# A change to a kernel

A Trainium2 kernel in Tile. Each change is traced through the code before it is run; then its result is given, and at the end why.

## The inputs

From the reference program:

~~~python
D_MODEL = 1024
BATCH = 1
SEQ = 1024
DEPTH = 1
PLE_DIM = 256
HEAD_DIM = 64
ATTN_WIDTH = D_MODEL // 2
ATTN_HEADS = ATTN_WIDTH // HEAD_DIM
SSM_WIDTH = D_MODEL - ATTN_WIDTH
SSM_GROUP = 16
SSM_GROUPS = SSM_WIDTH // SSM_GROUP
SSM_STATE = 64
MIX_WIDTH = ATTN_WIDTH + SSM_WIDTH
IN_WIDTH = 4 * ATTN_WIDTH + 2 * SSM_WIDTH
DILATED_CONFIGS = ((128, 1), (512, 4), (2048, 16))
BLOCK_Q = 128
EPS = 1e-6
DT_MIN = 1e-3
DT_MAX = 1e-1
kernel_name = "hymba_s5_longnet_hybrid"
_drawn_inputs = setup_inputs
def setup_inputs(seed: int = 0) -> dict:
    key = jax.random.key(seed)
    ks = jax.random.split(key, 24)
    f32 = jnp.float32
    nrm = lambda k, shape, scale: jax.random.normal(k, shape, f32) * scale
    x = nrm(ks[0], (BATCH, SEQ, D_MODEL), 1.0)
    p = nrm(ks[1], (DEPTH, BATCH, SEQ, PLE_DIM), 1.0)
    mix_norm = 1.0 + nrm(ks[2], (DEPTH, D_MODEL), 0.02)
    w_in = nrm(ks[3], (DEPTH, D_MODEL, IN_WIDTH), D_MODEL ** -0.5)
    q_norm = 1.0 + nrm(ks[4], (DEPTH, HEAD_DIM), 0.02)
    k_norm = 1.0 + nrm(ks[5], (DEPTH, HEAD_DIM), 0.02)
    n_idx = jnp.arange(SSM_STATE, dtype=f32)
    lambda_re = -0.5 + nrm(ks[6], (DEPTH, SSM_GROUPS, SSM_STATE), 0.01)
    lambda_im = math.pi * n_idx + nrm(ks[7], (DEPTH, SSM_GROUPS, SSM_STATE), 0.01)
    log_dt = jax.random.uniform(ks[8], (DEPTH, SSM_GROUPS), f32, math.log(DT_MIN), math.log(DT_MAX))
    b_re = nrm(ks[9], (DEPTH, SSM_GROUPS, SSM_STATE, SSM_GROUP), (2.0 * SSM_GROUP) ** -0.5)
    b_im = nrm(ks[10], (DEPTH, SSM_GROUPS, SSM_STATE, SSM_GROUP), (2.0 * SSM_GROUP) ** -0.5)
    c_re = nrm(ks[11], (DEPTH, SSM_GROUPS, SSM_GROUP, SSM_STATE), (2.0 * SSM_STATE) ** -0.5)
    c_im = nrm(ks[12], (DEPTH, SSM_GROUPS, SSM_GROUP, SSM_STATE), (2.0 * SSM_STATE) ** -0.5)
    d_skip = nrm(ks[13], (DEPTH, SSM_WIDTH), 1.0)
    w_glu = nrm(ks[14], (DEPTH, SSM_WIDTH, SSM_WIDTH), SSM_WIDTH ** -0.5)
    b_glu = nrm(ks[15], (DEPTH, SSM_WIDTH), 0.02)
    w_out = nrm(ks[16], (DEPTH, MIX_WIDTH, D_MODEL), MIX_WIDTH ** -0.5)
    ple_norm = 1.0 + nrm(ks[17], (DEPTH, D_MODEL), 0.02)
    w_ple_gate = nrm(ks[18], (DEPTH, D_MODEL, D_MODEL), D_MODEL ** -0.5)
    w_ple_proj = nrm(ks[19], (DEPTH, PLE_DIM, D_MODEL), PLE_DIM ** -0.5)
    return {"x": x, "p": p, "mix_norm": mix_norm, "w_in": w_in, "q_norm": q_norm,
            "k_norm": k_norm, "lambda_re": lambda_re, "lambda_im": lambda_im, "log_dt": log_dt,
            "b_re": b_re, "b_im": b_im, "c_re": c_re, "c_im": c_im, "d_skip": d_skip,
            "w_glu": w_glu, "b_glu": b_glu, "w_out": w_out, "ple_norm": ple_norm,
            "w_ple_gate": w_ple_gate, "w_ple_proj": w_ple_proj}
def setup_inputs(seed=0):
    import zlib
    import numpy as np
    out = dict(_drawn_inputs(seed))
    spreads = {}
    factors = {'mix_norm': 8.0,
     'q_norm': 8.0,
     'k_norm': 8.0,
     'lambda_re': 64.0,
     'lambda_im': 60.088,
     'log_dt': 60.4,
     'b_re': 64.0,
     'b_im': 64.0,
     'c_re': 64.0,
     'c_im': 64.0,
     'b_glu': 39.639,
     'ple_norm': 64.0,
     'p': 2.9,
     'w_ple_gate': 4.34,
     'w_ple_proj': 2.901}
    for name, (base, spread) in spreads.items():
        noise = np.random.default_rng([zlib.crc32(name.encode()), seed]).standard_normal(out[name].shape)
        drawn = base * np.exp(spread * noise) if base else spread * noise
        out[name] = __import__('jax').numpy.asarray(drawn.astype(out[name].dtype))
    for name, factor in factors.items():
        out[name] = (out[name] * factor).astype(out[name].dtype)
    return out
~~~

## The kernel

This version passes the check below. Parts that the changes do not touch are left out, as marked.

~~~python
import math
from contextlib import ExitStack
import numpy as np
import concourse.bass as bass
import concourse.tile as tile
from concourse import mybir
from concourse._compat import with_exitstack
F32 = mybir.dt.float32
F32R = mybir.dt.float32r
F16 = mybir.dt.float16
I32 = mybir.dt.int32
AF = mybir.ActivationFunctionType
OP = mybir.AluOpType
AX = mybir.AxisListType
BANKS = {"big": 2, "s": 3, "t": 2, "pv": 1}
PSUM = bass.MemoryType.PSUM
DRAM = bass.MemoryType.DRAM
AHEAD = 3000
WARM = 5
XA = 1
MX = "S"
GL = "QV"
GLA = "Q"
UE = "QV"
SB2 = "QQQQQQQV"
GA = 1
GB = ("big", "s", "big", "s")
LASTC = ((0, 512), (512, 768), (768, 1024))
FP = 1000
FRP = 1000
RY = "V"
F7 = "s"
HOLD = (0, 1, 4, 5)
BO = (0, 1, 2, 3, 4, 5, 6, 7)
NA = (0, 1)
YP = (1000, 1000)
SE = "VVVVVQV"
XC = 512
RAW = (3, 2)
LE = ["Q"] * 3 + ["QV"] * 5
HE = ["V"] * 3 + ["AV"] * 5
EY = "QVQVQVQV"
LG = "QV"
LO = {"s": "QV", "a": "QV"}
LP = {"s": 3000, "a": 3000}
EM = "VVVV"
EG = "QQQQ"
EA = "QQ"
ATT = 300
GS = (1, 1, 1, 1, 1, 0, 0, 0)
VS = (1, 1, 1, 1, 1, 1, 1, 1)
VB = ("big", "big", "t", "big", "big", "big", "big", "big")
QB = ("big", "s", "big", "s")
VG = ((0, 1), (2,), (3,), (4,), (5,), (6,), (7,))
OS = (2,) * 8 + (3,) * 8
PB = {"prb": (2, 2), "hl": (2, 2), "pt": (3, 2)}
SB = (2, 1, 1, 1, 4, 4, 4, 6)
P = 128
S = 1024
D = 1024
KT = 8
NB = 8
H = 8
G = 32
EPS = 1e-6
MAGIC = 12582912.0
PI3 = (3.140625, 9.67502593994140625e-4, 1.509957990978376432e-7)
LN2 = (0.693359375, -2.12194440e-4)
EXPC = (1.9875691500e-4, 1.3981999507e-3, 8.3334519073e-3, 4.1665795894e-2, 1.6666665459e-1, 5.0000001201e-1)
SINC = (-2.3818232621796236e-08, 2.752090403416347e-06, -0.00019840767713571623, 0.008333330181173016,
        -0.16666666597353905)
COSC = (1.9899310115715143e-09, -2.7524251492344324e-07, 2.480103449754998e-05, -0.001388888420340662,
        0.04166666648348895, -0.49999999997601074)
MULT = (1, 128, 8, 2, 256, 16, 4, 512, 32, 8, 64)
@with_exitstack
def hybrid_layer(ctx: ExitStack, tc: tile.TileContext, a: dict, dbg=None):
    nc = tc.nc
    V, A, Q = nc.vector, nc.scalar, nc.gpsimd
    class T:
        held = False
        @staticmethod
        def matmul(*args, **kw):
            i = nc.tensor.matmul(*args, **kw)
            if T.held:
                tc.keep_in_program_order(i)
        @staticmethod
        def transpose(*args, **kw):
            i = nc.tensor.transpose(*args, **kw)
            if T.held:
                tc.keep_in_program_order(i)
    E = {"Q": Q, "V": V}
    cp = ctx.enter_context(tc.tile_pool(name="cp", bufs=1))
    ps = ctx.enter_context(tc.tile_pool(name="ps", bufs=2, space=PSUM))
    dr = ctx.enter_context(tc.tile_pool(name="dr", bufs=1, space=DRAM))
    def bank(tag, name, shape=(P, 512)):
        return ps.tile(list(shape), F32, tag=tag, name=name, bufs=BANKS[tag])
    def const(name, shape, src):
        t = cp.tile(list(shape), F32, name=name)
        nc.sync.dma_start(t, src)
        return t
    def bcast_rows(ap, n):
        return ap.unsqueeze(0).to_broadcast([P, n])
    u_s = dr.tile([4, 8, P, P], F32, name="u_s")
    k_s = dr.tile([512, 240], F32, name="k_s")
    sg_s = dr.tile([512, S], F32, name="sg_s")
    sa_s = dr.tile([NB, P, 512], F32, name="sa_s")
    yg_s = dr.tile([512, S], F32, name="yg_s")
    h_s = dr.tile([D, S], F32, name="h_s")
    def mm3(o, lh, ll, rh, rl, first, last):
        T.matmul(o, lh, rh, start=first, stop=False)
        T.matmul(o, lh, rl, start=False, stop=False)
        T.matmul(o, ll, rh, start=False, stop=last)
    def rsqrt(pool, v, shape, tag, steps=3):
        y = pool.tile(list(shape), I32, tag=tag + "y", name=tag + "y")
        t = pool.tile(list(shape), F32, tag=tag + "t", name=tag + "t")
        V.tensor_scalar(y, v.bitcast(I32), 1, None, op0=OP.logical_shift_right)
        V.tensor_scalar(y, y, -1.0, float(0x5F3759DF), op0=OP.mult, op1=OP.add)
        f = y.bitcast(F32)
        for _ in range(steps):
            V.tensor_tensor(t, f, f, op=OP.mult)
            V.scalar_tensor_tensor(t, t, -0.5, v, op0=OP.mult, op1=OP.mult)
            V.scalar_tensor_tensor(f, t, 1.5, f, op0=OP.add, op1=OP.mult)
        return f
    ident = cp.tile([P, P], F32, name="ident")
    wp = ctx.enter_context(tc.tile_pool(name="wp", bufs=4, side="right"))
    rp = ctx.enter_context(tc.tile_pool(name="rp", bufs=2, side="right"))
    ph1 = ExitStack()
    rawp = [ph1.enter_context(tc.tile_pool(name="raw1", bufs=RAW[0], side="right"))]
    xp = ph1.enter_context(tc.tile_pool(name="xp", bufs=1, side="right"))
    mixn = xp.tile([P, KT], F32, name="mixn")
    MQ = {"Q": Q, "A": A, "S": nc.sync}
    ones = cp.tile([P, 1], F32, name="ones")
    warm = cp.tile([P, 1], F32, name="warm")
    with tc.high_priority(offset=2 * AHEAD):
        V.memset(ones, 1.0)
        A.activation(warm, ones, AF.Square)
        MQ[MX].dma_start(mixn, a["mix_norm"])
        wt_ = bank("t", "warm", (P, 256))
        for _ in range(WARM):
            T.matmul(wt_, ones.to_broadcast([P, P]), ones.to_broadcast([P, 256]), start=True, stop=True)
    sp = ExitStack()
    s1 = sp.enter_context(tc.tile_pool(name="s1", bufs=1))
    wbp = sp.enter_context(tc.tile_pool(name="wbp", bufs=2))
    def load_w(pool, src, k, c0, tagp="w", gain=None, nbuf=8, lo="QV", pri=AHEAD):
        with tc.high_priority(offset=pri):
            return load_w_(pool, src, k, c0, tagp, gain, nbuf, lo)
    def load_w_(pool, src, k, c0, tagp, gain, nbuf, lo_on):
        raw = rawp[0].tile([P, 512], F32, tag="wr", name=f"{tagp}r{k}_{c0}")
        nc.sync.dma_start(raw, src[k * P:(k + 1) * P, c0:c0 + 512])
        th, tl = ("pg", "pg") if tagp == "pg" else (tagp + "h", tagp + "l")
        hi = pool.tile([P, 512], F32R, tag=th, name=f"{tagp}h{k}_{c0}", bufs=nbuf)
        lo = pool.tile([P, 512], F32R, tag=tl, name=f"{tagp}l{k}_{c0}", bufs=nbuf)
        if gain is None:
            A.activation(hi, raw, AF.Copy)
            E[lo_on[k % len(lo_on)]].tensor_tensor(lo, raw, hi.bitcast(F32), op=OP.subtract)
        else:
            A.activation(hi, raw, AF.Copy, scale=gain)
            V.scalar_tensor_tensor(lo, raw, gain, hi.bitcast(F32), op0=OP.mult, op1=OP.subtract)
        return hi, lo
    xps = [ph1.enter_context(tc.tile_pool(name=f"x{k}", bufs=1, side="right")) for k in range(KT)]
    xh = [xps[k].tile([P, S], F32R, name=f"xh{k}") for k in range(KT)]
    xl = [xps[k].tile([P, S], F32R, name=f"xl{k}") for k in range(KT)]
    rrp = ExitStack()
    rr = rrp.enter_context(tc.tile_pool(name="rr", bufs=1, side="right"))
    rrow = rr.tile([P, S], F32, name="rrow")
    xrp = ExitStack()
    xq = xrp.enter_context(tc.tile_pool(name="xq", bufs=1, side="right"))
    ss = xq.tile([P, S], F32, name="ss")
    col = cp.tile([P, 3 * NB], F32, name="col")
    rcol, rsq_, vcol = col[:, 0:NB], col[:, NB:2 * NB], col[:, 2 * NB:3 * NB]
    def stats_cols(ss, name, out_col):
        t = bank("t", name + "c", (P, NB))
        for b in range(NB):
            T.matmul(t[:, b:b + 1], ss[:, b * P:(b + 1) * P], ones, start=True, stop=True)
        V.tensor_scalar(vcol, t, 1.0 / D, EPS, op0=OP.mult, op1=OP.add)
        r = rsqrt(cp, vcol, [P, NB], "rs")
        V.tensor_copy(out_col, r)
    def stats_rows(name, out_col, out_row):
        for n in range(2):
            m = bank("t", f"{name}r{n}")
            for b in range(4):
                T.matmul(m[:, b * P:(b + 1) * P], out_col[:, 4 * n + b:4 * n + b + 1].to_broadcast([P, P]),
                         ident, start=True, stop=True)
            V.tensor_copy(out_row[:, n * 512:(n + 1) * 512], m)
    wu = []
    acc = [bank(("big", "big", "s", "s", "s", "pv")[j], f"u{j}") for j in range(6)]
    for k in range(KT):
        xr = xq.tile([P, S], F32, tag="xr", name=f"xr{k}", bufs=4)
        with tc.high_priority(offset=AHEAD):
            nc.sync.dma_start(xr[:, 0:XC], a["x"][k * P:(k + 1) * P, 0:XC])
        wu.append(load_w(wp, a["w_in"], k, 2048))
        if XC < S:
            with tc.high_priority(offset=AHEAD):
                nc.sync.dma_start(xr[:, XC:], a["x"][k * P:(k + 1) * P, XC:])
        if k == 0:
            nc.sync.dma_start(ident, a["ident"])
        for n in range(2):
            c = slice(n * 512, (n + 1) * 512)
            with tc.high_priority(offset=AHEAD if k < XA else 0):
                A.activation(xh[k][:, c], xr[:, c], AF.Copy, scale=mixn[:, k:k + 1])
                V.scalar_tensor_tensor(xl[k][:, c], xr[:, c], mixn[:, k:k + 1], xh[k].bitcast(F32)[:, c],
                                       op0=OP.mult, op1=OP.subtract)
        for j in range(6):
            f, n = divmod(j, 2)
            c = slice(n * 512, (n + 1) * 512)
            mm3(acc[j], wu[k][0][:, f * P:(f + 1) * P], wu[k][1][:, f * P:(f + 1) * P],
                xh[k][:, c], xl[k][:, c], k == 0, k == KT - 1)
        if k == 0:
            A.activation(ss, xr, AF.Square)
        else:
            A.activation(xr, xr, AF.Square)
            (Q if k % 2 else V).tensor_tensor(ss, ss, xr, op=OP.add)
    uraw = [xq.tile([P, S], F32, tag="xr", name=f"uraw{f}", bufs=4) for f in range(4)]
    with tc.high_priority(offset=AHEAD):
        for j in range(6):
            A.activation(uraw[j // 2][:, (j % 2) * 512:(j % 2 + 1) * 512], acc[j], AF.Copy)
    acc = [bank("big", f"u{j}") for j in (6, 7)]
    for k in range(KT):
        for n in range(2):
            mm3(acc[n], wu[k][0][:, 3 * P:], wu[k][1][:, 3 * P:], xh[k][:, n * 512:(n + 1) * 512],
                xl[k][:, n * 512:(n + 1) * 512], k == 0, k == KT - 1)
    with tc.high_priority(offset=AHEAD):
        for n in range(2):
            A.activation(uraw[3][:, n * 512:(n + 1) * 512], acc[n], AF.Copy)
    with tc.high_priority(offset=AHEAD):
        stats_cols(ss, "st1", rcol)
        V.tensor_tensor(rsq_, rcol, rcol, op=OP.mult)
    def feat_tile(w, f, n, tag, name):
        o = bank(tag, name)
        c = slice(n * 512, (n + 1) * 512)
        for k in range(KT):
            mm3(o, w[k][0][:, f * P:(f + 1) * P], w[k][1][:, f * P:(f + 1) * P],
                xh[k][:, c], xl[k][:, c], k == 0, k == KT - 1)
        return o
    def ev(name, shape=(P, 512)):
        return rp.tile(list(shape), F32, tag="ev", name=name, bufs=4)
    def wa(name, shape, dt=F32):
        return rp.tile(list(shape), dt, tag="wa", name=name, bufs=2)
    def wb(name, shape, dt=F32):
        return wbp.tile(list(shape), dt, tag="wb", name=name, bufs=2)
    def tok_tiles(w, bs, names, tag):
        os_ = [bank(tag, name) for name in names]
        for k in range(KT):
            for o, b in zip(os_, bs):
                c = slice(b * P, (b + 1) * P)
                mm3(o, xh[k][:, c], xl[k][:, c], w[k][0], w[k][1], k == 0, k == KT - 1)
        return os_
    def gates():
        w = [load_w(wp, a["w_in"], k, 1536, lo=GLA) for k in range(KT)]
        for bs in ((0, 1), (2,), (3,), (4,), (5,), (6,), (7,)):
            for b, o in zip(bs, tok_tiles(w, bs, [f"ga{b}" for b in bs], "big")):
                gt_ = ev(f"gate_a{b}")
# ... lines 253 to 269 left out
    def gate_out():
        gt_, f, n = gated.pop(0)
        A.activation(gt_, gt_, AF.Silu)
        A.dma_start(sg_s[f * P:(f + 1) * P, n * 512:(n + 1) * 512], gt_)
    gates_ = gates()
    def fill(n=1):
        for _ in range(n):
            next(gates_, None)
    T.held = True
    fill()
    stats_rows("st1", rcol, rrow)
    def p16(name):
        return s1.tile([P, G, 16], F32, tag="p16", name=name, bufs=9)
    def par(name, shape, src):
        t = p16(name) if len(shape) == 3 else s1.tile(list(shape), F32, name=name)
        for hf in range(2):
            nc.sync.dma_start(t[hf * 64:(hf + 1) * 64], src)
        return t
    lre = par("lre", [P, G], a["lambda_re"])
    lim = par("lim", [P, G], a["lambda_im"])
    ldt = s1.tile([P, G], F32, name="ldt")
# ... lines 291 to 295 left out
    dsk = s1.tile([P, 4], F32, name="dsk")
    nc.sync.dma_start(dsk, a["d_skip"])
    eye16 = s1.tile([P, 16], F32, name="eye16")
    nc.sync.dma_start(eye16, a["eye16"])
    sgn = s1.tile([P, 1], F32, name="sgn")
    V.memset(sgn[0:64], 1.0)
    V.memset(sgn[64:128], -1.0)
    mvec = s1.tile([P, 11], F32, name="mvec")
    for i_, m in enumerate(MULT):
        Q.memset(mvec[:, i_:i_ + 1], float(m))
    pa, pb = (s1.tile([P, 34, G], F32, name=n) for n in ("pa", "pb"))
# ... lines 307 to 314 left out
    def tmp(shape=(P, G), dt=F32, tag=None, bufs=12):
        cnt[0] += 1
        return s1.tile(list(shape), dt, tag=tag or "tmp", name=f"tmp{cnt[0]}", bufs=bufs)
    def named(n, shape=(P, G)):
        return s1.tile(list(shape), F32, name=n)
    def tt(o, x, y, op):
        V.tensor_tensor(o, x, y, op=op)
        return o
    def ts(o, x, s, op, s2_=None, op2=None):
        if op2 is None:
            V.tensor_scalar(o, x, s, None, op0=op)
        else:
            V.tensor_scalar(o, x, s, s2_, op0=op, op1=op2)
        return o
    def stt(o, x, s, y, op, op2):
        V.scalar_tensor_tensor(o, x, s, y, op0=op, op1=op2)
        return o
    def exp_exact(o, x):
        live = ts(tmp(), x, -87.3, OP.is_ge)
# ... lines 334 to 353 left out
    def half_turns(k, x):
        ts(k, x, 1.0 / math.pi, OP.mult, MAGIC, OP.add)
        return ts(k, k, MAGIC, OP.subtract)
    def reduced(o, k, x):
        for c in PI3:
            x = stt(o, k, -c, x, OP.mult, OP.add)
        return o
    kf = half_turns(tmp(), th)
    r = reduced(tmp(), kf, th)
    def wide(n):
        return p16(n).rearrange("p g c -> p (g c)")[:, 0:11 * G].rearrange("p (m g) -> p m g", m=11)
# ... lines 365 to 387 left out
    are, aim = mcs[:, 0], msn[:, 0]
# ... lines 389 to 404 left out
    def bc(x, n):
        return x.unsqueeze(2).to_broadcast([P, G, n])
    ba, bb = p16("ba"), p16("bb")
    w16 = p16("w16")
    Q.tensor_tensor(ba, bre, bc(scr, 16), op=OP.mult)
    tt(w16, bim, bc(sci, 16), OP.mult)
    tt(ba, ba, w16, OP.subtract)
    Q.tensor_tensor(bb, bim, bc(scr, 16), op=OP.mult)
    tt(w16, bre, bc(sci, 16), OP.mult)
    tt(bb, bb, w16, OP.add)
    def turned(xa, xb, ya, yb, i, n, shape):
        mre, mim = (x[:, i:i + n].unsqueeze(2).to_broadcast(shape) for x in (mcs, msn))
        w = [p16(f"pw{i}{j}").rearrange("p g c -> p (g c)")[:, 0:n * shape[2] * G].rearrange(
            "p (s m g) -> p s m g", s=n, g=G) for j in range(2)]
        tt(ya, xa, mre, OP.mult)
        tt(w[0], xb, mim, OP.mult)
        tt(ya, ya, w[0], OP.add)
        tt(yb, xb, mre, OP.mult)
        tt(w[1], xa, mim, OP.mult)
        tt(yb, yb, w[1], OP.subtract)
    def sets(x):
        return x[:, 0:27].rearrange("p (s i) g -> p s i g", s=3)
    va, vb = sets(pa), sets(pb)
    for j, m in enumerate((1, 2, 4)):
        turned(va[:, :, 0:m], vb[:, :, 0:m], va[:, :, m:2 * m], vb[:, :, m:2 * m], 3 * j, 3, [P, 3, m, G])
    turned(*(x[:, a_:a_ + 8].unsqueeze(1) for a_ in (18, 26) for x in (pa, pb)), 10, 1, [P, 1, 8, G])
    ts(pa[0:64, 8], mcs[0:64, 9], 1.0, OP.mult)
    ts(pa[64:128, 8], msn[64:128, 9], -1.0, OP.mult)
    ts(pb[0:64, 8], msn[0:64, 9], -1.0, OP.mult)
    ts(pb[64:128, 8], mcs[64:128, 9], -1.0, OP.mult)
    def rows(x, i, n, gs):
        return x[:, i:i + n, gs].rearrange("p i g -> p g i")
    fill(3)
    for f in range(4):
        ust = [s1.tile([P, 4, P], F32, tag="ust", name=f"ust{f}{e}", bufs=3) for e in range(2)]
        for n in range(2):
            o = uraw[f][:, n * 512:(n + 1) * 512]
            v5 = "p (b c e h) -> p e c b h"
            ov, rv = (t_.rearrange(v5, b=4, c=4, e=2) for t_ in (o, rrow[:, n * 512:(n + 1) * 512]))
            for e in range(2):
              with tc.high_priority(offset=AHEAD):
                E[UE[e]].tensor_tensor(ust[e][:, :, n * 64:(n + 1) * 64].rearrange("p c (b h) -> p c b h", b=4),
                                ov[:, e], rv[:, e], op=OP.mult)
        for e in range(2):
            nc.sync.dma_start(u_s[f, 4 * e:4 * e + 4].rearrange("j p k -> p j k"), ust[e])
    xrp.close()
    s2 = sp.enter_context(tc.tile_pool(name="s2", bufs=2))
    kz = s1.tile([P, 240], F32, name="kz")
    bmt = [s1.tile([P, 320], F32, name=f"bm{j}") for j in range(2)]
    bm = [t_[:, 0:256].rearrange("p (j x) -> p j x", x=64) for t_ in bmt]
    bmd = [t_.rearrange("p (j x) -> p j x", x=80)[:, :, 0:16] for t_ in bmt]
    Q.memset(kz, 0.0)
    for j in range(2):
        Q.memset(bmt[j], 0.0)
    def q4(name, shape=(P, 4, P), tag="tt", bufs=SB[7]):
        return s2.tile(list(shape), F32, tag=tag, name=name, bufs=bufs)
    def over_l(x, n):
        return x.unsqueeze(3).to_broadcast([P, 4, n, 16])
    def over_c(x, n):
        return x.unsqueeze(2).to_broadcast([P, 4, n, 16])
    def kern_build(i):
        f, h2 = divmod(i, 2)
        gs = slice(4 * i, 4 * i + 4)
        nm = f"_{f}{h2}"
        g = q4("g" + nm, (P, 4, 8, 16), "g", SB[2])
        w = q4("gw" + nm, (P, 4, 9, 16), "cw", SB[3])
        Q.tensor_tensor(g, over_l(rows(pa, 0, 8, gs), 8), over_c(ba[:, gs], 8), op=OP.mult)
        E[SE[0]].tensor_tensor(w[:, :, 0:8], over_l(rows(pb, 0, 8, gs), 8), over_c(bb[:, gs], 8), op=OP.mult)
        E[SE[1]].tensor_tensor(g, g, w[:, :, 0:8], op=OP.add)
        cpw = q4("cp" + nm, (P, 4, 9, 16), "cp", SB[4])
        w = q4("cw" + nm, (P, 4, 9, 16), "cw", SB[3])
        Q.tensor_tensor(cpw, over_l(rows(pa, 0, 9, gs), 9), over_c(cre[:, gs], 9), op=OP.mult)
        E[SE[2]].tensor_tensor(w, over_l(rows(pb, 0, 9, gs), 9), over_c(cim[:, gs], 9), op=OP.mult)
        E[SE[3]].tensor_tensor(cpw, cpw, w, op=OP.add)
        V.tensor_copy(bmd[h2], g[:, :, 0, :])
        return g, cpw
    def kern_pe(i, g, cpw):
        f, h2 = divmod(i, 2)
        nm = f"_{f}{h2}"
        fr = slice(f * P, (f + 1) * P)
        gp = bank("t", "gp" + nm)
        for j in range(4):
            T.transpose(gp[:, j * P:(j + 1) * P], g[:, j].rearrange("p l c -> p (l c)"), ident)
        gt = [q4(f"gt{ri}" + nm, (P, 4, P), "gt", SB[5]) for ri in range(2)]
        for ri in range(2):
            A.activation(gt[ri].rearrange("p g (u s) -> p g u s", u=2),
                         gp.rearrange("p (g s) -> p g s", g=4)[:, :, 64 * ri:64 * ri + 64].unsqueeze(2)
                         .to_broadcast([P, 4, 2, 64]), AF.Copy)
        if not h2:
            kps[f] = bank("pv", f"kp{f}")
        kp = kps[f]
        for j in range(4):
            T.matmul(kp[64 * h2:64 * h2 + 64, 0:P], bm[h2][:, j, :],
                     cpw[:, j, 0:8, :].rearrange("p l c -> p (l c)"), start=j == 0, stop=j == 3)
        if h2:
            stt(kz[:, 112:128], eye16, dsk[:, f:f + 1], kp[:, 0:16], OP.mult, OP.add)
            A.activation(kz[:, 128:240], kp[:, 16:P], AF.Copy)
            nc.sync.dma_start(k_s[fr], kz)
            wts[f] = s2.tile([P, 8, P], F32, tag="wt", name=f"wt{f}", bufs=SB[1])
            for jr in range(8):
                nc.sync.dma_start(wts[f][16 * jr:16 * jr + 16],
                                  k_s[fr, 16 * jr:16 * jr + P].rearrange("(g c) f -> c g f", c=16))
        return gt
    def ssm_inputs(f):
        ut = s2.tile([P, 8, P], F32, tag="ut", name=f"ut{f}", bufs=SB[0])
        nc.sync.dma_start(ut.rearrange("p g k -> p (g k)"), u_s[f].rearrange("j (c g) k -> (j c) (g k)", g=8))
        return ut
    def table(i):
        gs = slice(4 * i, 4 * i + 4)
        nm = f"_{i // 2}{i % 2}"
        tc_, tf = q4("tc" + nm, tag="e", bufs=SB[6]), q4("tf" + nm, tag="e", bufs=SB[6])
        def hi_(x):
            return rows(x, 9, 8, gs).unsqueeze(3).to_broadcast([P, 4, 8, 16])
        def lo_(x):
            return rows(x, 18, 16, gs).unsqueeze(2).to_broadcast([P, 4, 8, 16])
        def v4(x):
            return x.rearrange("p g (a b) -> p g a b", b=16)
        w = q4("ew" + nm)
        Q.tensor_tensor(v4(tc_), hi_(pa), lo_(pa), op=OP.mult)
        E[SE[4]].tensor_tensor(v4(w), hi_(pb), lo_(pb), op=OP.mult)
        E[SE[5]].tensor_tensor(tc_, tc_, w, op=OP.subtract)
        A.activation(tf[0:64], tc_[64:128], AF.Copy, scale=-1.0)
        A.activation(tf[64:128], tc_[0:64], AF.Copy)
        return tc_, tf
    def scan_pe(i, gt, ut):
        nm = f"_{i // 2}{i % 2}"
        uth = ut[:, 4 * (i % 2):4 * (i % 2) + 4]
        vp = [bank("s", f"vp{ri}" + nm) for ri in range(2)]
        for ri in range(2):
            for j in range(4):
                T.matmul(vp[ri][:, j * P:(j + 1) * P], gt[ri][:, j, :], uth[:, j, :], start=True, stop=True)
        return [x.rearrange("p (g k) -> p g k", g=4) for x in vp]
    def ssm_scan(i, vp3, tc_, tf, cpw):
        g0, nm = 4 * i, f"_{i // 2}{i % 2}"
        w, w2 = q4("w" + nm), q4("wf" + nm)
        tt(w, vp3[0], tc_, OP.mult)
        tt(w2, vp3[1], tf, OP.mult)
        E[SE[6]].tensor_tensor(w, w, w2, op=OP.add)
        y = q4("y" + nm)
        for j in range(4):
            V.tensor_tensor_scan(y[:, j, :], r8[:, g0 + j:g0 + j + 1].to_broadcast([P, P]), w[:, j, :], 0.0,
                                 op0=OP.mult, op1=OP.add)
        n = P - 1
        xs = []
        for t_, eng in ((tc_, V), (tf, V)):
            x = q4(f"xpv{len(xs)}" + nm)
            Q.memset(x[:, :, 0], 0.0)
            eng.tensor_tensor(x[:, :, 1:], y[:, :, 0:n], t_[:, :, 0:n], op=OP.mult)
            xs.append(x)
        return xs
    def ssm_cp(i, cpw):
        cpi = q4(f"cpi_{i // 2}{i % 2}", (P, 4, 8, 16), "cpi", 2)
        for hf in range(2):
            A.activation(cpi[64 * hf:64 * hf + 64], cpw[64:128, :, 1:9], AF.Copy)
        A.activation(cpw[64:128, :, 1:9], cpw[0:64, :, 1:9], AF.Copy)
        return cpi
    def ssm_out(f, h2, xpv, ygt, cpw, ut, wt):
        nm = f"_{f}{h2}"
        uth, wth = ut[:, 4 * h2:4 * h2 + 4], wt[:, 4 * h2:4 * h2 + 4]
        yp = bank("s", "yp" + nm)
        for j in range(4):
            o = yp[:, j * P:(j + 1) * P]
            T.matmul(o, uth[:, j, :], wth[:, j, :], start=True, stop=False)
            T.matmul(o, xpv[0][:, j, :], cpw[:, j, 1:9, :].rearrange("p l c -> p (l c)"), start=False, stop=False)
            T.matmul(o, xpv[1][:, j, :], xpv[2][:, j].rearrange("p l c -> p (l c)"), start=False, stop=True)
        for e in range(2):
            A.activation(ygt[e][:, :, 4 * h2:4 * h2 + 4, :].rearrange("p i g c -> p g i c"),
                         yp.rearrange("p (g i c) -> p g i c", g=4, i=8)[:, :, 4 * e:4 * e + 4], AF.Gelu)
    def ssm_store(f, ygt):
        fr = slice(f * P, (f + 1) * P)
        for e in range(2):
            yt = bank("t", f"yt{f}{e}")
            for c in range(4):
                T.transpose(yt[:, c * P:(c + 1) * P],
                            ygt[1 - e][:, 3 - c].rearrange("p g c -> p (g c)"), ident)
            yo = wb(f"yo{f}{e}", (P, 8, 4, 16))
            A.activation(yo.rearrange("p b c h -> p c b h"),
                         yt.rearrange("p (c b h) -> p c b h", c=4, b=8), AF.Copy)
            nc.sync.dma_start(
                yg_s[fr].rearrange("p (b c e h) -> p b c e h", b=8, c=4, e=2)[:, :, :, e, :], yo)
    kps, wts, ygt, xpv = {}, {}, {}, {}
    gcp = {i: kern_build(i) for i in range(2)}
    tabs = {0: table(0)}
    inp = {0: ssm_inputs(0)}
    fill(2)
    gt = {0: kern_pe(0, *gcp[0])}
    fill()
    gt[1] = kern_pe(1, *gcp[1])
    for i in range(9):
        if i:
            xpv[i - 1].append(ssm_cp(i - 1, gcp[i - 1][1]))
        if i < 8:
            f = i // 2
            if i % 2 == 0 and f < 3:
                inp[f + 1] = ssm_inputs(f + 1)
            vp3 = scan_pe(i, gt[i], inp[f])
        fill()
        if i < 8:
            xpv[i] = ssm_scan(i, vp3, *tabs[i], gcp[i][1])
        if i + 2 < 8:
            gcp[i + 2] = kern_build(i + 2)
        if i + 1 < 8:
            tabs[i + 1] = table(i + 1)
        if i:
            f, h2 = divmod(i - 1, 2)
            if not h2:
                ygt[f] = [wa(f"ygt{f}{e}", (P, 4, 8, 16)) for e in range(2)]
            ssm_out(f, h2, xpv[i - 1], ygt[f], gcp[i - 1][1], inp[f], wts[f])
        if i < 1:
            fill()
        if i + 2 < 8:
            gt[i + 2] = kern_pe(i + 2, *gcp[i + 2])
        if i % 2 == 1 and i > 1:
            ssm_store(i // 2 - 1, ygt[i // 2 - 1])
    fill(16)
    T.held = False
    ssm_store(3, ygt[3])
    sp.close()
    rrp.close()
    kvp = ExitStack()
    at = kvp.enter_context(tc.tile_pool(name="at", bufs=1))
    ph2 = ExitStack()
    b2 = ph2.enter_context(tc.tile_pool(name="b2", bufs=2))
    b3, turn = [], {}
    def b2t(tag, name, shape, bufs, dt=F32):
        return b2.tile(list(shape), dt, tag=tag, name=name, bufs=bufs)
    def buf(tag, name, shape, dt=F32):
        turn[tag] = turn.get(tag, 0) + 1
        i = b3 and turn[tag] % sum(PB[tag]) >= PB[tag][0]
        return b3[0].tile(list(shape), dt, tag=tag, name=name, bufs=PB[tag][1]) if i else \
            b2t(tag, name, shape, PB[tag][0], dt)
    def halves(name):
        return buf("hl", name, (P, 10, P), F16)
    qh, ql, ks = (at.tile([P, H, S], F16, name=n) for n in ("qh", "ql", "ks"))
    gv = b2t("prb", "gv", (P, 64), PB["prb"][0])
    vc = at.tile([P, 4, H, 2, 64], F16, name="vc")
    gq, gk = ev("gq", (P, 64)), ev("gk", (P, 64))
    nc.sync.dma_start(gq, bcast_rows(a["q_norm"], 64))
    nc.sync.dma_start(gk, bcast_rows(a["k_norm"], 64))
    gc = cp.tile([P, 4], F32, name="gc")
    gm, lm, igm = gc[:, 0:1], gc[:, 1:2], gc[:, 2:3]
    stt(gv, gq, -0.125, gk, OP.mult, OP.mult)
    V.tensor_reduce(gm, gv, axis=AX.X, op=OP.max)
    V.tensor_reduce(lm, gv, axis=AX.X, op=OP.min)
    stt(gm, lm, -1.0, gm, OP.mult, OP.max)
    ts(gm, gm, 1.0, OP.max)
    V.reciprocal(igm, gm)
    ts(gv, gv, igm, OP.mult)
    mask = const("mask", [P, 4 * P + 7 * 32], a["mask"])
    ts(mask, mask, igm, OP.mult, -1.0, OP.mult)
    def per_head(x):
        return x.unsqueeze(2).to_broadcast([P, 8, 64])
    for which, c0 in (("q", 0), ("k", 512)):
        w = [load_w(wp, a["w_in"], k, c0) for k in range(KT)]
        for bp in range(4):
            ms = rp.tile([P, 2, 8], F32, tag="ms", name=f"ms{which}{bp}")
            raws = []
            pair = (2 * bp, 2 * bp + 1)
            for b, o in zip(pair, tok_tiles(w, pair, [f"{which}{b}" for b in pair], QB[bp])):
                o = o.rearrange("p (h d) -> p h d", d=64)
                raw, sq = ev(f"raw{which}{b}", (P, 8, 64)), wa(f"sq{which}{b}", (P, 8, 64))
                with tc.high_priority(offset=100):
                    A.activation(sq, o, AF.Square)
                    if which == "q":
                        V.tensor_tensor(raw, o, gv.unsqueeze(1).to_broadcast([P, 8, 64]), op=OP.mult)
                    else:
                        A.activation(raw, o, AF.Copy)
                V.tensor_reduce(ms[:, b % 2], sq, axis=AX.X, op=OP.add)
                raws.append(raw)
            bs = slice(2 * bp, 2 * bp + 2)
            tt(ms, ms, rsq_[:, bs].unsqueeze(2).to_broadcast([P, 2, 8]), OP.mult)
            ts(ms, ms, 1.0 / 64, OP.mult, EPS, OP.add)
            rs = rsqrt(rp, ms, [P, 2, 8], "qs")
            tt(rs, rs, rcol[:, bs].unsqueeze(2).to_broadcast([P, 2, 8]), OP.mult)
            for b in (2 * bp, 2 * bp + 1):
                raw, c = raws[b % 2], slice(b * P, (b + 1) * P)
                Q.tensor_tensor(raw, raw, per_head(rs[:, b % 2]), op=OP.mult)
                if which == "q":
                    both = raw.unsqueeze(2).to_broadcast([P, 8, 2, 64])
                    hi, lo = (halves(f"{which}{n}{b}")[:, 0:8] for n in "hl")
                    hv, lv = (t_.rearrange("p h (u d) -> p h u d", u=2) for t_ in (hi, lo))
                    A.activation(hv, both, AF.Copy)
                    tt(lv, both, hv, OP.subtract)
                    nc.sync.dma_start(qh[:, :, c], hi, transpose=True)
                    nc.sync.dma_start(ql[:, :, c], lo, transpose=True)
                else:
                    hl = halves(f"{which}{b}")[:, 0:8]
                    A.activation(hl[:, :, 0:64], raw, AF.Copy)
                    tt(hl[:, :, 64:128], raw, hl[:, :, 0:64], OP.subtract)
                    nc.sync.dma_start(ks[:, :, c], hl, transpose=True)
    ma, ms_ = {}, {}
    def split(hi, lo, src, eng=Q):
        A.activation(hi, src, AF.Copy)
        eng.tensor_tensor(lo, src, hi.bitcast(F32), op=OP.subtract)
    def mdense(b, n):
        return mask[:, (3 - b) * P:(3 - b + n) * P]
    def mfar(b):
        return mask[:, 4 * P + (7 - b) * 32:4 * P + (7 - b) * 32 + P]
    dense_kb = {0: (0, 1), 1: (0, 2), 2: (0, 3), 3: (0, 4), 4: (3, 5), 5: (4, 6), 6: (4, 7), 7: (4, 8)}
    def far_scores(far, b, hd):
        for qq, st_ in ((qh, True), (ql, False)):
            for c in range(4):
                T.matmul(far[32 * c:32 * c + 32], qq[:, hd, b * P + 32 * c:b * P + 32 * c + 32],
                         ks[:, hd, 0:512].rearrange("p (b q) -> p b q", q=P)[:, :, 32 * c:32 * c + 32],
                         start=st_, stop=not st_, tile_position=(0, 32 * c))
    def attention():
        held = []
        def output(b):
            n, at_ = b // 4, atok.pop(b)
            tp = bank("t", f"at{b}").rearrange("p (r t) -> p r t", t=P)
            for j in range(4):
                T.transpose(tp[:, j], at_[:, j], ident)
            if n not in ma:
                ma[n] = quad(f"mah{n}"), quad(f"mal{n}")
            split(*(t_[:, b % 4] for t_ in ma[n]), tp.rearrange("p r t -> p (r t)"), V)
        atok, gates_of = {}, {}
        for i_, b in enumerate(BO):
# ... lines 722 to 726 left out
            pv = bank("pv", f"pv{b}").rearrange("p (h d) -> p h d", d=64)
            first = True
            def row_min(hd, out, sc, msk, init, acc_):
                V.tensor_tensor_reduce(out, sc, msk, gm, init, op0=OP.add, op1=OP.min, accum_out=acc_[:, hd:hd + 1])
            gates_of[b] = b2t("ga", f"ga{b}", (P, 8, 64), GA)
            nc.sync.dma_start(gates_of[b].rearrange("p h d -> p (h d)"), sa_s[b])
            for h0 in range(0, H, m):
                pr_ = buf("prb", f"p{b}{h0}", (P, 5, P))
                sc = bank("s", f"sc{b}{h0}")
                if b == 7 and h0 % 4 == 0:
                    far7 = bank(F7, f"far{b}{h0}")
                    for j in range(4):
                        far_scores(far7[:, j * P:(j + 1) * P], b, h0 + j)
                elif nf and b < 7:
                    far_scores(sc[:, n * P:nt * P], b, h0)
                for i in range(m):
                    for qq, st_ in ((qh, True), (ql, False)):
                        T.matmul(sc[:, i * n * P:(i + 1) * n * P], qq[:, h0 + i, b * P:(b + 1) * P],
                                 ks[:, h0 + i, k0 * P:k1 * P], start=st_, stop=not st_)
                if nf:
                    far = far7[:, h0 % 4 * P:(h0 % 4 + 1) * P] if b == 7 else sc[:, n * P:nt * P]
# ... lines 748 to 756 left out
                if HE[b][h0 % len(HE[b])] == "A":
                    A.activation(hl[:, 0:na], pr_[:, 0:na], AF.Copy)
                else:
                    V.tensor_copy(hl[:, 0:na], pr_[:, 0:na])
                E[LE[b][h0 % len(LE[b])]].tensor_tensor(hl[:, na:2 * na], pr_[:, 0:na], hl[:, 0:na], op=OP.subtract)
                pt = buf("pt", f"pt{b}{h0}", (P, 10, P), F16)
                nc.sync.dma_start(pt[:, 0:2 * na], hl[:, 0:2 * na], transpose=True)
                for i in range(m):
                    hd = h0 + i
                    end = hd == H - 1
                    for j in range(n):
                        for lp, lv in ((0, 0), (0, 1), (1, 0)):
                            T.matmul(pv[:, hd], pt[:, nf + i * nt + j + na * lp, :], vv[:, k0 + j, hd, lv, :],
                                     start=first, stop=end and not nf and j == n - 1 and lp == 1)
                            first = False
                    if nf:
                        for lp, lv in ((0, 0), (0, 1), (1, 0)):
                            for c in range(4):
                                T.matmul(pv[32 * c:32 * c + 32, hd], pt[:, na * lp, 32 * c:32 * c + 32],
                                         vc[:, c, hd, lv, :], start=False, stop=end and lp == 1,
                                         tile_position=(0, 32 * c))
                if h0 + m < H:
                    yield
            if i_ not in HOLD:
                for b_ in list(atok):
                    output(b_)
# ... lines 783 to 787 left out
            tt(atok[b].rearrange("p r (h d) -> p (r h) d", d=64), pv, gl, OP.mult)
            if i_ not in HOLD:
                output(b)
            yield
    att = attention()
    def step(n):
        for _ in range(n):
            with tc.high_priority(offset=ATT):
                next(att, None)
    vv = at.tile([P, NB, H, 2, 64], F16, name="vv")
    sc_ = cp.tile([P, 12 + NB], F32, name="vscale")
# ... lines 799 to 803 left out
    with tc.high_priority(offset=AHEAD):
        V.tensor_reduce(sc_[:, 10:11], fro, axis=AX.X, op=OP.add)
        fp = bank("t", "fp", (P, 1))
        T.matmul(fp, ones.to_broadcast([P, P]), sc_[:, 10:11], start=True, stop=True)
        V.tensor_copy(sc_[:, 11:12], fp)
        sr = rsqrt(cp, sc_[:, 11:12], [P, 1], "rs", 0)
# ... lines 810 to 812 left out
    for g in VG:
      for b, o in zip(g, tok_tiles(w, g, [f"v{b}" for b in g], VB[g[0]])):
# ... lines 815 to 818 left out
        with tc.high_priority(offset=AHEAD):
            o3 = o.rearrange("p (h d) -> p h d", d=64)
            A.activation(vv[:, b, :, 0, :], o3, AF.Copy, scale=rv[:, b:b + 1])
            stt(vv[:, b, :, 1, :], o3, rv[:, b:b + 1], vv[:, b, :, 0, :], OP.mult, OP.subtract)
        step(VS[b])
    ph1.close()
    rawp[0] = ctx.enter_context(tc.tile_pool(name="raw2", bufs=RAW[1], side="right"))
    mpx = ExitStack()
    mp = mpx.enter_context(tc.tile_pool(name="mp", bufs=6, side="right"))
    b3.append(ph2.enter_context(tc.tile_pool(name="b3", bufs=2, side="right")))
    def quad(name):
        return mp.tile([P, 4, 512], F32R, tag="mx", name=name, bufs=6)
    def ld(name):
        return ev(name)
    bg = cp.tile([P, 4], F32, name="bg")
# ... lines 834 to 890 left out
    def spill(f, n, c, xr):
        nc.sync.dma_start(h_s[f * P:(f + 1) * P, c], xr)
# ... lines 893 to 896 left out
    hp = ctx.enter_context(tc.tile_pool(name="hp", bufs=1))
    ssb = hp.tile([P, S], F32, name="ssb")
    plen = hp.tile([P, KT], F32, name="plen")
    nc.sync.dma_start(plen, a["ple_norm"])
    hh_ = [hp.tile([P, S], F32R, name=f"hh{k}") for k in range(KT)]
    hl_ = [hp.tile([P, S], F32R, name=f"hl{k}") for k in range(KT)]
    def finish(f, n, c, xr):
        A.activation(hh_[f][:, c], xr, AF.Copy)
        tt(hl_[f][:, c], xr, hh_[f].bitcast(F32)[:, c], OP.subtract)
        if f == 0:
            A.activation(ssb[:, c], xr, AF.Square)
        else:
            A.activation(xr, xr, AF.Square)
            E[SB2[f]].tensor_tensor(ssb[:, c], ssb[:, c], xr, op=OP.add)
    out_proj("a", h_s, 1.0, finish)
    rrow = hp.tile([P, S], F32, name="rrow2")
    mpx.close()
    ep = ctx.enter_context(tc.tile_pool(name="ep", bufs=24, side="right"))
    def page(name, dt=F32R):
        return ep.tile([P, 512], dt, tag="pg", name=name, bufs=24)
# ... lines 917 to 925 left out
    for sec in range(2):
        w = [load_w(wp, a["w_ple_gate"], k, sec * 512, gain=plen[:, k:k + 1]) for k in range(KT)]
        wq = [load_w(ep, a["w_ple_proj"], k, sec * 512, "pg", nbuf=24) for k in range(2)]
        for fi in range(4):
            f = sec * 4 + fi
            fs = slice(fi * P, (fi + 1) * P)
            last = f == 7
            def proj():
                for n in range(2):
                    es.append(bank("t", f"pe{f}{n}"))
                    for k in range(2):
                        mm3(es[n], wq[k][0][:, fs], wq[k][1][:, fs], *pp[k, n], k == 0, k == 1)
            def gate(os_, cs):
                for k in range(KT):
                    for o, c in zip(os_, cs):
                        mm3(o[:, 0:c.stop - c.start], w[k][0][:, fs], w[k][1][:, fs], hh_[k][:, c], hl_[k][:, c],
                            k == 0, k == KT - 1)
            def store(o, c):
                n, d, m = c.start // 512, slice(c.start % 512, (c.stop - 1) % 512 + 1), c.stop - c.start
                hs, gt_ = (page(f"{x}{f}{c.start}", F32)[:, 0:m] for x in ("hs", "gg"))
                Q.tensor_tensor(hs, hh_[f].bitcast(F32)[:, c], hl_[f].bitcast(F32)[:, c], op=OP.add)
                tt(gt_, o[:, 0:m], rrow[:, c], OP.mult)
                A.activation(gt_, gt_, AF.Sigmoid)
                tt(gt_, es[n][:, d], gt_, OP.mult)
                (V if last else Q).tensor_tensor(gt_, gt_, hs, op=OP.add)
                nc.sync.dma_start(a["out"][f * P:(f + 1) * P, c], gt_)
            es = []
            if last:
                proj()
                for c in LASTC:
# ... lines 956 to 965 left out
def _tokens(x):
    f = x.shape[1]
    y = np.asarray(x).reshape(8, 16, 2, 4, f)[:, :, ::-1, ::-1, :]
    return np.ascontiguousarray(y.transpose(4, 0, 3, 2, 1).reshape(f, S))
def _untokens(y):
    f = y.shape[0]
    x = np.asarray(y).reshape(f, 8, 4, 2, 16).transpose(1, 4, 3, 2, 0)[:, :, ::-1, ::-1, :]
    return np.ascontiguousarray(x.reshape(S, f))
def _w_in_columns():
    n = np.arange(3072)
    n[2048:2560] = n[2048:2560].reshape(4, 8, 16).transpose(0, 2, 1).reshape(512)
    return n
def _mask():
# ... lines 979 to 982 left out
    def lnn(dl):
        n = ((dl >= 0) & (dl <= 128)).astype(int) + ((dl >= 0) & (dl % 4 == 0) & (dl <= 512)) \
            + ((dl >= 0) & (dl % 16 == 0) & (dl <= 2048))
        return np.where(n > 0, np.log(np.maximum(n, 1)), neg).astype(np.float32)
    m = np.zeros((P, 4 * P + 7 * 32), np.float32)
    for i, d in enumerate((3, 2, 1, 0)):
        m[:, i * P:(i + 1) * P] = lnn(off[:, None] + 128 * d - off[None, :])
    s = np.arange(32)
    e2, h2 = 1 - s // 16, s % 16
    for i, d in enumerate((7, 6, 5, 4, 3, 2, 1)):
        k = (8 * h2 + 4 * e2)[None, :] + c[:, None]
        m[:, 4 * P + i * 32:4 * P + (i + 1) * 32] = neg if d == 1 else lnn(off[:, None] + 128 * d - k)
    return m
def _layout(inputs):
    i = {k: np.asarray(v) for k, v in inputs.items()}
    c = np.ascontiguousarray
    def cols(v):
        return c(v.reshape(-1, P).T)
    return {
# ... lines 1002 to 1022 left out
        "eye16": c(np.tile(np.eye(16, dtype=np.float32), (8, 1))),
        "mask": _mask(),
    }
def kernel(**inputs):
    import concourse.bacc as bacc
    from concourse.bass_utils import run_bass_kernel_spmd
    nc = bacc.Bacc("TRN2", target_bir_lowering=False, num_devices=1, dynamic_dma_scratch_size=512)
    arrays, aps = {}, {}
    for name, v in _layout(inputs).items():
        arrays[f"in_{name}"] = v
        aps[name] = nc.dram_tensor(f"in_{name}", v.shape, mybir.dt.from_np(v.dtype), kind="ExternalInput").ap()
    aps["out"] = nc.dram_tensor("out_t", (D, S), F32, kind="ExternalOutput").ap()
    with tile.TileContext(nc, schedule_with_timeline_sim=True) as tc:
        hybrid_layer(tc, aps)
    r = run_bass_kernel_spmd(nc, [arrays], core_ids=[0])
    return _untokens(r.results[0]["out_t"])[None]
~~~

## The check

Each version is built for the chip and then run in the instruction-level simulator with its race detector on. The run must end, and the outputs must be finite and agree with the reference within bounds. A version can fail by a data race, a semaphore race, a deadlock, NaN or inf, wrong values, a read of memory that it has not written, or a refusal by the build. The simulator fills memory that was never written with NaN and refuses most reads of bytes that still belong to an earlier tile. Tile gives a tile its slot at its first write; tiles of one tag take their slots in the order in which the code first writes them, while other ready work may be reordered; a deadlock over slots is found when the kernel is built.

## Change 1, to the kernel above

~~~diff
--- before.py
+++ after.py
@@ -75,7 +75,7 @@
 @with_exitstack
 def hybrid_layer(ctx: ExitStack, tc: tile.TileContext, a: dict, dbg=None):
     nc = tc.nc
-    V, A, Q = nc.vector, nc.scalar, nc.gpsimd
+    V, Q = nc.vector, nc.gpsimd
     class T:
         held = False
         @staticmethod
@@ -89,6 +89,19 @@
             if T.held:
                 tc.keep_in_program_order(i)
     E = {"Q": Q, "V": V}
+    class AH:
+        @staticmethod
+        def activation(*args, **kw):
+            i = nc.scalar.activation(*args, **kw)
+            if AH.held:
+                if AH.last is not None:
+                    tc.add_manual_dep(i.ins, AH.last.name, mybir.DependencyInfo(
+                        mybir.DependencyClass.NoSync, mybir.DependencyReason.DATA), reason="order")
+                AH.last = i.ins
+            return i
+        held, last = False, None
+        dma_start = staticmethod(nc.scalar.dma_start)
+    A = AH
     cp = ctx.enter_context(tc.tile_pool(name="cp", bufs=1))
     ps = ctx.enter_context(tc.tile_pool(name="ps", bufs=2, space=PSUM))
     dr = ctx.enter_context(tc.tile_pool(name="dr", bufs=1, space=DRAM))
@@ -151,7 +164,7 @@
         hi = pool.tile([P, 512], F32R, tag=th, name=f"{tagp}h{k}_{c0}", bufs=nbuf)
         lo = pool.tile([P, 512], F32R, tag=tl, name=f"{tagp}l{k}_{c0}", bufs=nbuf)
         if gain is None:
-            A.activation(hi, raw, AF.Copy)
+            nc.scalar.activation(hi, raw, AF.Copy)
             E[lo_on[k % len(lo_on)]].tensor_tensor(lo, raw, hi.bitcast(F32), op=OP.subtract)
         else:
             A.activation(hi, raw, AF.Copy, scale=gain)
@@ -523,9 +536,10 @@
         Q.tensor_tensor(v4(tc_), hi_(pa), lo_(pa), op=OP.mult)
         E[SE[4]].tensor_tensor(v4(w), hi_(pb), lo_(pb), op=OP.mult)
         E[SE[5]].tensor_tensor(tc_, tc_, w, op=OP.subtract)
+        return tc_, tf
+    def table_f(tc_, tf):
         A.activation(tf[0:64], tc_[64:128], AF.Copy, scale=-1.0)
         A.activation(tf[64:128], tc_[0:64], AF.Copy)
-        return tc_, tf
     def scan_pe(i, gt, ut):
         nm = f"_{i // 2}{i % 2}"
         uth = ut[:, 4 * (i % 2):4 * (i % 2) + 4]
@@ -585,9 +599,11 @@
     kps, wts, ygt, xpv = {}, {}, {}, {}
     gcp = {i: kern_build(i) for i in range(2)}
     tabs = {0: table(0)}
+    table_f(*tabs[0])
     inp = {0: ssm_inputs(0)}
     fill(2)
     gt = {0: kern_pe(0, *gcp[0])}
+    AH.held = True
     fill()
     gt[1] = kern_pe(1, *gcp[1])
     for i in range(9):
@@ -614,8 +630,11 @@
             fill()
         if i + 2 < 8:
             gt[i + 2] = kern_pe(i + 2, *gcp[i + 2])
+        if i + 1 < 8:
+            table_f(*tabs[i + 1])
         if i % 2 == 1 and i > 1:
             ssm_store(i // 2 - 1, ygt[i // 2 - 1])
+    AH.held = False
     fill(16)
     T.held = False
     ssm_store(3, ygt[3])
~~~

### Trace

1. Hunks in order.
   - `V, Q = nc.vector, nc.gpsimd` drops the direct name `A`.
   - A class `AH` wraps `nc.scalar.activation`. While `AH.held` is set, each new activation gets a NoSync edge to the previous one. `dma_start` is passed through, and `A = AH`.
   - `load_w_` without gain calls `nc.scalar.activation` directly, outside the chain.
   - `table` loses its two activations, which become `table_f` (tag `e`, tile `tf`).
   - `table_f(*tabs[0])` runs right after `table(0)`, and `AH.held = True` comes after `kern_pe(0)`.
   - In the loop, `table_f(*tabs[i + 1])` comes after `kern_pe(i + 2)` and before `ssm_store`. `AH.held = False` follows the loop.

2. Names. Does `AH.held` resolve inside the static method? It is read at call time, when `AH` is bound in the enclosing function, and `held, last = False, None` sets it in the class body. The printed uses of `A` are `activation`, `dma_start` and the dictionary entry `"A": A`; all resolve. The first held call has `AH.last` as `None` and adds no edge. Any use of `A` in the omitted lines is not visible.

3. Does `tf` have its bytes before it is read? `tabs[i + 1]` is made in trip i, `table_f` writes both halves of `tf` in trip i, and `tt(w2, vp3[1], tf, OP.mult)` reads it in trip i+1. For i = 0 the pre-loop call covers it. At i = 7 both `table` and `table_f` are skipped. The two writes cover partitions 0-63 and 64-127. Closed.

4. Tag `e` has `SB[6]` = 4 slots. Writes go tc0, tf0, tc1 (trip 0), tf1 (end of trip 0), tc2 (trip 1). The order tc, tf, tc, tf is kept. tc2 needs tc0's slot, last read in `ssm_scan(0)` of trip 0, earlier in the program. Closed by that line.

5. What does the chain forbid? ACT now runs its held activations in program order. A hazard needs an activation X waiting, itself or through the work whose data it reads, for a slot that is freed only through an activation Y placed after X. Data edges run forward in the program, so only slot releases can point backward. The tags and banks that held activations write are `gt`, `cpi`, `wa` (ygt), `wb` (yo), and those of the gates (partly left out).

6. `gt`, 4 slots: `kern_pe(2)` in trip 0 needs gt(0)'s pair, last read by `scan_pe(0)` earlier in trip 0. In trip 3, `kern_pe(5)` needs gt(3)'s pair, read by `scan_pe(3)` earlier in that trip. `cpi`, 2 slots: made at the head of trip i, read by `ssm_out` in the same trip. Both close.

7. `g` has one slot. g1 is built before `kern_pe(0)` in program order yet waits for its transposes. No held activation lies between, because `AH.held = True` comes after `kern_pe(0)`. Later, `kern_build(i + 2)` needs `kern_pe(i + 1)`, which ran one trip earlier. Closed.

8. `wa`: `bufs=2`, and each f takes two tiles: `ygt[f] = [wa(f"ygt{f}{e}", ...) for e in range(2)]`. Their first writes are the Gelu activations in `ssm_out`. Trip 1 fills both slots with ygt[0][0] and ygt[0][1]; trip 2 writes their other halves (`h2` = 1).
   In trip 3, `ssm_out` with f = 1, h2 = 0 writes ygt[1][0] and ygt[1][1]. Both slots still belong to ygt[0], whose last readers are the transposes of `ssm_store(0)`. With i = 3, `i // 2 - 1` is 0, so that store stands at the end of the same trip, after the Gelus. The release points backward, so the question is whether those transposes need a later activation.

9. PE order in trip 3 is fixed by `T.held`: `scan_pe(3)`, the gate fill, `ssm_out` matmuls, `kern_pe(5)` transposes and kp matmuls, then `ssm_store(0)` transposes. Tag `t` has `BANKS["t"]` = 2.
   From the printed lines, its tenants are gp3 (trip 1), gp4 (trip 2), gp5 (trip 3), yt00, yt01. gp5 takes gp3's bank, already evacuated by gt(3)'s activations in trip 1. yt00 takes gp4's bank, evacuated in trip 2. yt01 needs gp5 or yt00 evacuated.

10. Who evacuates them? gp5 is read by the `gt[ri]` activations of `kern_pe(5)`; yt00 by the `yo` activation of `ssm_store`. The chain puts both after the two Gelus of trip 3, since `ssm_out` is called before `kern_pe(i + 2)` and `ssm_store`.

11. Can the Gelus go first? The e = 0 store transposes `ygt[1 - e]`, that is ygt[0][1], into yt00, which frees one `wa` slot. Gelu e = 0 takes that slot for ygt[1][0]. Gelu e = 1 needs the slot of ygt[0][0], last read by the transposes into yt01.
    So the circle is: Gelu e = 1 waits for the yt01 transposes; those wait for a `t` bank; that bank waits for the gt(5) or the `yo` activation; both wait for Gelu e = 1. A different placement of the slots does not help, since two live ygt[0] tiles fill both.

12. Did the earlier version close this? There the gt(5) activations had no edge to the Gelus, so they could empty gp5 first, letting yt01 run and free ygt[0][0]. The new chain removes exactly that freedom. A NoSync edge carries no semaphore, but it fixes the order of the held activations on ACT, so a blocked Gelu also holds the held activations that follow it.

13. Could some unseen use of `wa` or `t` in the gates open the circle? More tenants only take slots and banks away; the counts 2 and 2 are printed. The gates' own `ev` order under the chain is left out and is not needed.

14. Remaining places. `load_w_` outside the chain leaves weight splits free to move, and `hi` is still written by ACT before `lo` reads it. With `held` false after the loop, `fill(16)` and `ssm_store(3)` are unchained. No new unordered access appears, since NoSync edges are added and the data dependences stay.

15. Weighing: the only fault found is the circle in trip 3, over two `wa` slots and two `t` banks. It rests on fixed PE and ACT orders rather than on timing, so it should meet every schedule. The expected result is a deadlock, most likely reported while the kernel is built.

Verdict before the run: it deadlocks (chance of passing: 4 in 100).

### Result

The version deadlocked.

~~~text
DeadlockException: Deadlock detected!
Tile wh0_0_2106 (needed by I-2108, InstActivation from kernel.py::167) is waiting for a slot of tag 'wh' of pool 'wp' (bufs=8); all of that tag's slots are held by wh0_2560_1131, wh1_2560_1137, wh2_2560_1143, wh3_2560_1149, wh4_2560_1155, wh5_2560_1161, wh6_2560_1167, wh7_2560_1173.
Tile wr3_0_2122 (needed by I-2123, InstDMACopy from kernel.py::162) is waiting for a slot of tag 'wr' of pool 'raw1' (bufs=3); all of that tag's slots are held by wr0_0_2104, wr1_0_2110, wr2_0_2116.
Tile ut3_1651 (needed by I-1652, InstDMACopy from kernel.py::523) is waiting for a slot of tag 'ut' of pool 's2' (bufs=2); all of that tag's slots are held by ut1_1117, ut2_1406.
Tile yt01_1639 (needed by I-1640, InstMatmult from kernel.py::88) is waiting for a slot of tag 't' of pool 'ps' (bufs=2); all of that tag's slots are held by gp_21_1604, yt00_1631.
Tile ygt11_1588 (needed by I-1603, InstActivation from kernel.py::95) is waiting for a slot of tag 'wa' of pool 'rp' (bufs=2); all of that tag's slots are held by ygt00_1358, ygt10_1587.
Tile g_31_1815 (needed by I-1817, InstTensorTensor from kernel.py::484) is waiting for a slot of tag 'g' of pool 's2' (bufs=1); all of that tag's slots are held by g_30_1708.
Tile cp_31_1820 (needed by I-1822, InstTensorTensor from kernel.py::489) is waiting for a slot of tag 'cp' of pool 's2' (bufs=4); all of that tag's slots are held by cp_11_1346, cp_20_1468, cp_21_1575, cp_30_1713.
Tile cw_31_1821 (needed by I-1823, InstTensorTensor from kernel.py::490) is waiting for a slot of tag 'cw' of pool 's2' (bufs=1); all of that tag's slots are held by gw_31_1816.
If the tiles on a line above must be live at the same time, raise bufs= for their tag or give some of them another tag.
  line 1054, in kernel: with tile.TileContext(nc, schedule_with_timeline_sim=True) as tc:
~~~

## Trying a fix

Step 11 found this circle. `ygt11` is Gelu e = 1 of trip 3, held out of `wa` by `ygt00` and `ygt10`; `yt01` is held out of `t` by `gp_21` and `yt00`, whose evacuations the chain places after that Gelu.

~~~diff
--- before.py
+++ after.py
@@ -622,4 +622,6 @@
         if i + 1 < 8:
             tabs[i + 1] = table(i + 1)
+        if i % 2 == 1 and i > 1:
+            ssm_store(i // 2 - 1, ygt[i // 2 - 1])
         if i:
             f, h2 = divmod(i - 1, 2)
@@ -633,6 +635,4 @@
         if i + 1 < 8:
             table_f(*tabs[i + 1])
-        if i % 2 == 1 and i > 1:
-            ssm_store(i // 2 - 1, ygt[i // 2 - 1])
     AH.held = False
     fill(16)
~~~

In trips 3, 5 and 7 the store now precedes the Gelus that reuse both `wa` slots. Its data was completed one trip earlier. `yt00` and `yt01` take the banks of `gp_11` and `gp_20`, already evacuated, and the `yo` activations come before `gp_21` needs a bank. Tile counts do not grow. A backward slot release in the left-out gate lines, likely in `ev` or `wb`, remains the main risk. Chance of passing: 85 in 100.

The patched version passed the check.

The run confirms that the circle over the `wa` slots and the `t` banks is gone and that no gate tile or other slot blocks the build; the version was not run on a chip. The patch cures the fault and keeps the whole ScalarE chain. The two hunks are one move. It changes one order: in trips 3, 5 and 7 the store's transposes and `yo` activations now stand before the work of `ssm_out`, and in trips 3 and 5 also before that of `kern_pe` and `table_f`.

## Why change 1 failed

A tile waits while all slots of its tag are held, as the message states. Under a fixed ScalarE order, no held activation may need a slot whose release depends on a later one in the chain.

In the kernel before the change `ssm_out`, `kern_pe` and `ssm_store` were called in the same order, but the `gt` activations had no edge to the Gelus and could run ahead of them.

On a chip. The build stops while the instructions are being ordered, so no program exists and nothing reaches a chip.

The trace in hindsight. The forecast of a deadlock was right. Steps 8 to 11 decided it, and they hold.

Step 5 is false: "The tags and banks that held activations write are `gt`, `cpi`, `wa` (ygt), `wb` (yo), and those of the gates". Held activations also write `tf` (tag `e`), `kz` and `cpw` (tag `cp`). Step 4 covers the slots of `e`; the omission does not touch the circle.

Step 13 leaves the gate lines unread; the message shows no gate tile among the holders in the circle, and the patched version built with those lines as they were.

To carry over. When a change fixes program order on an engine whose work could be reordered before, check each slot whose release needs a later instruction of that engine: here the second `wa` tile and the `t` banks, whose readers were called after the Gelu.
